# A change to a kernel

A Trainium2 kernel in Tile. Each change is traced through the code before it is run; then its result is given, and at the end why.

## The inputs

From the reference program:

~~~python
D_MODEL = 2048
BATCH = 1
SEQ = 256
DEPTH = 1
CHUNK = 64
EPS = 1e-6
HALF_STEP = 0.5
D_FF = 5632
CONV_DIM = 1024
CONV_WIDTH = 31
RET_HEADS = 4
RET_QK_DIM = 256
RET_V_DIM = 512
RET_QK = RET_HEADS * RET_QK_DIM
RET_V = RET_HEADS * RET_V_DIM
ROPE_BASE = 10000.0
N_MOD_LAYER = 9
IN_COLS = 2 * CONV_DIM + 2 * RET_QK + 2 * RET_V + 2 * D_MODEL
kernel_name = "chunk_causal_conv_retention_hybrid"
_drawn_inputs = setup_inputs
def setup_inputs(seed: int = 0) -> dict:
    key = jax.random.key(seed)
    ks = iter(jax.random.split(key, 32))
    L, D = DEPTH, D_MODEL
    def w(shape, fan_in):
        return jax.random.normal(next(ks), shape, jnp.float32) * (fan_in ** -0.5)
    def gain(shape):
        return 1.0 + 0.05 * jax.random.normal(next(ks), shape, jnp.float32)
    def bias(shape):
        return 0.02 * jax.random.normal(next(ks), shape, jnp.float32)
    return {
        "x": jax.random.normal(next(ks), (BATCH, SEQ, D), jnp.float32),
        "c": jax.random.normal(next(ks), (BATCH, D), jnp.float32),
        "ada_w": w((L, D, N_MOD_LAYER * D), D),
        "ada_b": bias((L, N_MOD_LAYER * D)),
        "ffn1_norm": gain((L, D)),
        "ffn1_w1": w((L, D, D_FF), D),
        "ffn1_w3": w((L, D, D_FF), D),
        "ffn1_w2": w((L, D_FF, D), D_FF),
        "mix_norm": gain((L, D)),
        "w_in": w((L, D, IN_COLS), D),
        "conv_dw_w": w((L, CONV_WIDTH, CONV_DIM), CONV_WIDTH),
        "conv_dw_b": bias((L, CONV_DIM)),
        "conv_ln_g": gain((L, CONV_DIM)),
        "conv_ln_b": bias((L, CONV_DIM)),
        "conv_pw_w": w((L, CONV_DIM, D), CONV_DIM),
        "ret_gn_g": gain((L, RET_V)),
        "ret_gn_b": bias((L, RET_V)),
        "ret_w_o": w((L, RET_V, D), RET_V),
        "w_out": w((L, D, D), D),
        "ffn2_norm": gain((L, D)),
        "ffn2_w1": w((L, D, D_FF), D),
        "ffn2_w3": w((L, D, D_FF), D),
        "ffn2_w2": w((L, D_FF, D), D_FF),
        "final_norm": gain((D,)),
        "ada_f_w": w((D, 2 * D), D),
        "ada_f_b": bias((2 * D,)),
    }
def setup_inputs(seed=0):
    import zlib
    import numpy as np
    out = dict(_drawn_inputs(seed))
    spreads = {}
    factors = {'ffn1_norm': 2.854,
     'conv_dw_b': 8.0,
     'conv_ln_g': 5.811,
     'conv_ln_b': 34.281,
     'ret_gn_g': 4.753,
     'ret_gn_b': 30.437,
     'ffn2_norm': 3.407}
    for name, (base, spread) in spreads.items():
        noise = np.random.default_rng([zlib.crc32(name.encode()), seed]).standard_normal(out[name].shape)
        drawn = base * np.exp(spread * noise) if base else spread * noise
        out[name] = jnp.asarray(drawn.astype(out[name].dtype))
    for name, factor in factors.items():
        out[name] = (out[name] * factor).astype(out[name].dtype)
    return out
~~~

## The kernel

This version passes the check below. Parts that the changes do not touch are left out, as marked.

~~~python
from contextlib import ExitStack
import numpy as np
import concourse.bass as bass
import concourse.tile as tile
from concourse import mybir
from concourse._compat import with_exitstack
F32 = mybir.dt.float32
F32R = mybir.dt.float32r
BF16 = mybir.dt.bfloat16
AF = mybir.ActivationFunctionType
ALU = mybir.AluOpType
P = 128
T = 256
D = 2048
ND = D // P
CONV = 1024
NC = CONV // P
TAPS = 31
PAD = TAPS - 1
H = 4
QK = 256
VD = 512
CHUNK = 64
EPS = 1e-6
S0 = 6
SETS = 4
KCUTS = [[0, 1, 6, 11, 16], [0, 2, 6, 11, 16], [0, 3, 6, 11, 16], [0, 3, 6, 11, 16]]
PACE = 0.9, 0.5
RUN_UP = 6, 5, 8, 20
GROUPS = [28, 16]
WARM = 4, 12
RAW, HI, LO = 4, 5, 5
ADA_FFN1, ADA_GATES, ADA_OUT, ADA_FFN2 = 0.7, 0.35, 0.65, 0.35
TAPS_HEADS, TAPS_GATES = 3.8, 3.2
V_N1, V_NM, V_N2, V_NF = 0, 16, 32, 48
V_AB = 64
V_FB = V_AB + 9 * ND
V_DW = V_FB + 2 * ND
V_DB = V_DW + NC * TAPS
V_LG = V_DB + NC
V_LB = V_LG + NC
V_GG = V_LB + NC
V_GB = V_GG + ND
V_ALL = V_GB + ND
@with_exitstack
def hybrid_layer(ctx, tc, xT, c, vecs, rope, decay, adaT, w13, w13s, w13t, mixs, w2g, w_ab, w_qk, w_v, w_g,
                 w_gc, w_gr, w_pw, w_o, w_out, out):
    nc = tc.nc
    V = nc.vector
    A = nc.scalar
    PE = nc.tensor
    keep = ctx.enter_context(tc.tile_pool(name="keep", bufs=1))
    wp = ctx.enter_context(tc.tile_pool(name="wp", bufs=1))
    dram = ctx.enter_context(tc.tile_pool(name="dram", bufs=1, space=bass.MemoryType.DRAM))
    psum = ctx.enter_context(tc.tile_pool(name="psum", bufs=4, space=bass.MemoryType.PSUM))
    def sb(pool, shape, name, dt=F32, tag=None, bufs=None):
        return pool.tile(shape, dt, name=name, tag=tag or name, bufs=bufs)
    def bank(name="ps"):
        return psum.tile([P, 512], F32, name=name, tag="mm", bufs=8)
    crow = sb(keep, [1, D], "crow", tag="h")
    nc.sync.dma_start(crow, c)
    vec = sb(keep, [P, V_ALL], "vec")
    x = sb(keep, [P, ND, T], "x1", tag="x")
    x_away = dram.tile([P, ND, T], F32, name="x_away")
    pin = tc.keep_in_program_order
    def raw_load(src, n):
        r = wp.tile([P, 2048], F32, name="raw", tag="raw", bufs=RAW)
        nc.sync.dma_start(r[:, :n], src)
        return r
    def ada_load(j, t):
        return raw_load(adaT[(j * ND + t) * P:(j * ND + t + 1) * P, :], D)
    first = [ada_load(1, 0)]
    pin(nc.sync.dma_start(vec, vecs))
    for t in range(0, ND, 4):
        pin(nc.sync.dma_start(x[:, t:t + 4], xT[:, t:t + 4]))
    first.append(ada_load(0, 0))
    ones = sb(keep, [P, P], "ones")
    V.memset(ones, 1.0)
    spare = sb(keep, [P, T], "spare", BF16)
    V.memset(spare, 1.0)
    def run_up(n):
        ps = bank("run_up")
        for i in range(n):
            pin(PE.matmul(ps[:, 0:T], spare[:, 0:P], spare, start=True, stop=True, skip_group_check=True))
    cb = sb(keep, [P, D], "cb")
    def cb_part(u):
        ps = bank("cb_ps")
        pin(PE.matmul(ps, ones[0:1, :], crow[:, u * 512:(u + 1) * 512], start=True, stop=True))
        pin(A.activation(cb[:, u * 512:(u + 1) * 512], ps, AF.Silu))
    mod = sb(keep, [P, 11, ND], "mod")
    half_g = sb(keep, [P, 2, ND], "half_g")
    scale = sb(keep, [P, 4, ND], "scale")
    def apart(pool, name, n):
        if name not in set_apart:
            set_apart.add(name)
            nc.gpsimd.memset(pool.tile([P, n // 4], F32, name=name, tag=name, bufs=1), 0.0)
    set_apart = set()
    def ada_reduce(j, t, r):
        b = V_AB + j * ND + t
        tc.keep_in_program_order(V.tensor_tensor_reduce(r, r, cb, 1.0, vec[:, b:b + 1], op0=ALU.mult, op1=ALU.add,
                                                        accum_out=mod[:, j, t:t + 1]))
        if j in (2, 8):
            V.tensor_scalar(half_g[:, j // 8, t:t + 1], mod[:, j, t:t + 1], 0.5, None, op0=ALU.mult)
        elif j in SCALES:
            n, vn = SCALES[j]
            set_scale(n, j, vn, t, t + 1)
    def set_scale(n, j, vn, lo=0, hi=ND):
        V.scalar_tensor_tensor(out=scale[:, n, lo:hi], in0=mod[:, j, lo:hi], scalar=1.0,
                               in1=vec[:, vn + lo:vn + hi], op0=ALU.add, op1=ALU.mult)
    SCALES = {1: (0, V_N1), 4: (1, V_NM), 7: (2, V_N2), 10: (3, V_NF)}
    ada_todo = [(j, t) for j in (2, 4, 3, 5, 7, 6, 8, 10, 9) for t in range(ND)]
    credit = [0.0]
    ada_there = []
    def ada_ahead():
        if ada_todo:
            j, t = ada_todo.pop(0)
            ada_there.append((j, t, ada_load(j, t)))
    def ada_done():
        while ada_there:
            ada_reduce(*ada_there.pop(0))
    def ada_until(j, t=ND - 1):
        while (j, t) in ada_todo:
            ada_done()
            ada_ahead()
        if (j, t) in [e[:2] for e in ada_there]:
            ada_done()
# ... lines 127 to 129 left out
    later = []
    def after(n, fn):
        later.append([n, fn])
    def tick():
        ada_done()
        credit[0] += rate["ada"]
        if credit[0] >= 1.0:
            credit[0] -= 1.0
            ada_ahead()
        taps_credit[0] += rate["taps"]
        while taps_credit[0] >= 1.0:
            taps_credit[0] -= 1.0
            if taps:
                taps.pop(0)()
        due = []
        for e in later:
            e[0] -= 1
            if e[0] <= 0:
                due.append(e)
        for e in due:
            later.remove(e)
            e[1]()
    def flush_later():
        while later:
            later.sort(key=lambda e: e[0])
            later.pop(0)[1]()
    def prep(src, nk, w, ticks=True, pinned=False):
        n = nk * w
        r = raw_load(src, n)
        hk = (nk + 1) // 2
        got = []
        for k0 in range(0, nk, hk):
            k1 = min(nk, k0 + hk)
            c0, c1 = k0 * w, k1 * w
            apart(wp, "apart_w", 64)
            hi = wp.tile([P, 1024], F32R, name="hi", tag="hi", bufs=HI)
            i = A.copy(hi[:, :c1 - c0], r[:, c0:c1])
            if pinned:
                pin(i)
            lo = wp.tile([P, 1024], F32R, name="lo", tag="lo", bufs=LO)
            apart(wp, "apart_s", 192)
            V.tensor_tensor(lo[:, :c1 - c0], r[:, c0:c1], hi[:, :c1 - c0].bitcast(F32), op=ALU.subtract)
            for k in range(k0, k1):
                b = slice((k - k0) * w, (k - k0 + 1) * w)
                got.append((hi[:, b], lo[:, b], hi))
        if ticks:
            tick()
        return got
    def mm3(o, st, mv, start, stop, skip=False):
        PE.matmul(o, st[0], mv[0], start=start, stop=False, skip_group_check=skip)
        PE.matmul(o, st[0], mv[1], start=False, stop=False, skip_group_check=skip)
        PE.matmul(o, st[1], mv[0], start=False, stop=stop, skip_group_check=skip)
    def by_halves(o, st, mv, stop=False, skip=False):
        for c in (0, P):
            PE.matmul(o[:, c:c + P], st, mv[:, c:c + P], start=False, stop=stop, skip_group_check=skip)
    def gemm(o, w, mv, k0=0, k2=None, anew=False):
        n = len(w)
        if k2 is None:
            k2 = n
        while k0 < k2:
# ... lines 190 to 201 left out
            k0 = k1
    def pair(ws, mv, anew=False):
        ps = bank()
        for u in range(2):
            gemm(ps[:, u * T:(u + 1) * T], ws[u](), mv, anew=anew and u == 0)
        return ps
    def two(ps):
        return ps.rearrange("p (u t) -> p u t", u=2)
    eps = sb(keep, [P, 1], "eps")
    V.memset(eps, EPS)
    idle = sb(keep, [P, 1], "idle")
    ssq = sb(keep, [P, 2, T], "ssq")
    def table(f, seen):
        return A.activation(idle, seen, f, bias=eps[:, 0:1], scale=0.0)
    def warm(n, mv):
        ps = bank("warm")
        for i in range(n):
            PE.matmul(ps[:, 0:P], ones, mv[:, 0:P], start=True, stop=True, skip_group_check=True)
    def rstd_from(sums, n, name, pin=lambda i: i):
        y = sb(keep, [P, T], name + "_y", tag="rs_y")
        w = sb(keep, [P, T], name + "_w", tag="rs_w")
        r = sb(keep, [P, T], name + "_r", tag="rs_r")
        pin(A.activation(y, sums, AF.Abs_reciprocal_sqrt, bias=eps[:, 0:1], scale=1.0 / n))
        pin(V.tensor_scalar(w, sums, -0.5 / n, -0.5 * EPS, op0=ALU.mult, op1=ALU.add))
        pin(V.tensor_tensor(w, w, y, op=ALU.mult))
        pin(V.tensor_tensor(w, w, y, op=ALU.mult))
        pin(V.scalar_tensor_tensor(out=r, in0=w, scalar=1.5, in1=y, op0=ALU.add, op1=ALU.mult))
        return r
    def partition_sums(parts, name):
        ps = bank(name)[:, 0:T]
        for i, p in enumerate(parts):
            PE.matmul(ps, ones, p, start=i == 0, stop=i == len(parts) - 1)
        return ps
    def new_h():
        return sb(keep, [P, ND, 2, T], "h", F32R)
    def bc(r, n):
        return r.unsqueeze(1).to_broadcast([P, n, T])
    def squares(pool, t, tag="sq", bufs=1):
        if t == 0:
            A.activation(ssq, x[:, 0:2], AF.Square)
        else:
            sq = sb(pool, [P, 2, T], "sq", tag=tag, bufs=bufs)
            A.activation(sq, x[:, t:t + 2], AF.Square)
            V.tensor_tensor(ssq, ssq, sq, op=ALU.add)
    class Stream:
        def __init__(self, pool, gate, tags=("sq", "sq1")):
            self.pool, self.gate, self.tags = pool, gate, tags
        def into_x(self, t, ps):
            V.scalar_tensor_tensor(out=x[:, t], in0=ps, scalar=self.gate[:, t:t + 1], in1=x[:, t],
                                   op0=ALU.mult, op1=ALU.add)
        def add(self, t, ps, last=True, store=False):
            for u in range(2):
                self.into_x(t + u, ps[:, u * T:(u + 1) * T])
            if last:
                squares(self.pool, t, self.tags[0])
            if store:
                nc.scalar.dma_start(x_away[:, t:t + 2], x[:, t:t + 2])
        def finish(self, ws, mv, name, store=False, more=True):
            t = ND - 2
            sq = [sb(self.pool, [P, T], "sq1", tag=self.tags[1], bufs=2) for _ in range(2)]
            ps = bank()[:, 0:T]
            gemm(ps, ws[0](), mv)
            V.tensor_tensor(ssq[:, 0], ssq[:, 0], ssq[:, 1], op=ALU.add)
            self.into_x(t, ps)
            A.activation(sq[0], x[:, t], AF.Square)
            V.tensor_tensor(sq[0], sq[0], ssq[:, 0], op=ALU.add)
            ps, sums = bank()[:, 0:T], bank(name)[:, 0:T]
            w = ws[1]()
            gemm(ps, w, mv, 0, len(w) // 2)
            PE.matmul(sums, ones, sq[0], start=True, stop=False)
            gemm(ps, w, mv, len(w) // 2)
            self.into_x(t + 1, ps)
            V.tensor_tensor(sq[1], x[:, t + 1], x[:, t + 1], op=ALU.mult)
            if more:
                warm(WARM[0], ones)
            PE.matmul(sums, ones, sq[1], start=False, stop=True)
            if more:
                warm(WARM[1], sq[1])
            if store:
                nc.scalar.dma_start(x_away[:, t:t + 2], x[:, t:t + 2])
            return rstd_from(sums, D, name)
    def modulated(pool, dst, t, r, n, j, between=None, spare="s"):
        a = sb(pool, [P, T], "xr", tag="g", bufs=2)
        V.tensor_tensor(a, x[:, t], r, op=ALU.mult)
        if between:
            between()
        if t < 2:
            A.activation(dst[:, t, 0], a, AF.Identity, bias=mod[:, j, t:t + 1], scale=scale[:, n, t:t + 1])
            f = sb(pool, [P, T], "hf", tag=spare, bufs=4 if spare == "s" else 1)
            V.tensor_scalar(f, a, scale[:, n, t:t + 1], mod[:, j, t:t + 1], op0=ALU.mult, op1=ALU.add)
            V.tensor_tensor(dst[:, t, 1], f, dst[:, t, 0].bitcast(F32), op=ALU.subtract)
            return
        A.activation(a, a, AF.Identity, bias=mod[:, j, t:t + 1], scale=scale[:, n, t:t + 1])
        A.copy(dst[:, t, 0], a)
        V.tensor_tensor(dst[:, t, 1], a, dst[:, t, 0].bitcast(F32), op=ALU.subtract)
    def normed(pool, r, n, j, spare="s"):
        dst = new_h()
        for t in range(ND):
            modulated(pool, dst, t, r, n, j, spare=spare)
        return [dst[:, t] for t in range(ND)]
    def across_first(w, h, banks):
        for b0 in range(0, 2 * S0, S0):
            for half in range(3):
                for b in range(b0, b0 + S0):
                    pin(PE.matmul(banks[b // 2][:, b % 2 * T:(b % 2 + 1) * T], w[b][half // 2], h[:, half % 2],
                                  start=b % 2 == 0 and half == 0, stop=False, skip_group_check=True))
    def across(w, h, banks, start, stop, anew=False):
        for b in range(2 * S0):
            o = banks[b // 2][:, b % 2 * T:(b % 2 + 1) * T]
            if anew and b == 0:
                PE.matmul(o, w[b][0], h[:, 0], start=start, stop=False, skip_group_check=True)
                by_halves(o, w[b][0], h[:, 1], skip=True)
                by_halves(o, w[b][1], h[:, 0], stop, True)
                continue
            mm3(o, w[b], (h[:, 0], h[:, 1]), start and b % 2 == 0, stop, skip=True)
    def prep_first(src, between):
        n = S0 * P
        r = raw_load(src, 2 * n)
        his, los = [], []
        for u in range(2):
            apart(wp, "apart_w", 64)
            his.append(wp.tile([P, 1024], F32R, name="hi", tag="hi", bufs=HI))
            pin(A.copy(his[u][:, :n], r[:, u * n:(u + 1) * n]))
            los.append(wp.tile([P, 1024], F32R, name="lo", tag="lo", bufs=LO))
            apart(wp, "apart_s", 192)
        between()
        for u in range(2):
            pin(V.tensor_tensor(los[u][:, :n], r[:, u * n:(u + 1) * n], his[u][:, :n].bitcast(F32), op=ALU.subtract))
        return [(his[u][:, b * P:(b + 1) * P], los[u][:, b * P:(b + 1) * P], his[u]) for u in range(2) for b in range(S0)]
    def side_by_side(srcs, h, ks, banks, ticks=True):
        for i, k in enumerate(ks):
            w = prep(srcs[k], 2 * S0, P, ticks)
            across(w, h[k], banks, i == 0, i == len(ks) - 1, i == 1)
    def hidden(pool, s):
        a = sb(pool, [P, T], "a", tag="s", bufs=4)
        A.activation(a, s[:, 0], AF.Silu)
        V.tensor_tensor(a, a, s[:, 1], op=ALU.mult)
        hl = sb(pool, [P, 2, T], "s2", F32R, tag="s2", bufs=GROUPS[0] + 1)
        A.copy(hl[:, 0], a)
        V.tensor_tensor(hl[:, 1], a, hl[:, 0].bitcast(F32), op=ALU.subtract)
        return hl
    def ffn(pool, i, h, s, store, name):
        f0 = 0
        for g, n in enumerate(GROUPS):
            last = g == len(GROUPS) - 1
            begun = f0 + len(s)
            for f in range(begun, f0 + n):
                ps = pair([lambda u=u: prep(w13[i, u, f], ND, P) for u in range(2)], h, f == begun)
                s.append(hidden(pool, two(ps)))
            st = Stream(pool, half_g[:, i])
            cuts = [0, n] if n <= ND else [0, n // 2, n]
            for t in range(0, ND, 2):
                if last and t == ND - 4:
                    table(AF.Abs_reciprocal_sqrt, x[:, t - 1, 0:1])
                    ada_until(9 if i else 3)
                    ada_done()
                    rate["ada"] = 0.0
                ada_until(8 if i else 2, t + 1)
                if last:
                    ada_until(10 if i else 4, t + 1)
                ws = [lambda u=u: [e for a, b in zip(cuts, cuts[1:])
                                   for e in prep(w2g[i][g][t + u, :, a * P:b * P], b - a, P)]
                      for u in range(2)]
                if last and t == ND - 2:
                    return st.finish(ws, s, name, store, i == 0)
                st.add(t, pair(ws, s, t == 0), last, last and store)
            f0 += n
            s = []
    with tc.tile_pool(name="ffn1", bufs=1) as pool:
        hh = new_h()
        sq = [sb(pool, [P, 2, T], "sq", tag="s2", bufs=GROUPS[0] + 1) for _ in range(0, ND, 2)]
        ps = bank("r0")[:, 0:T]
        def square(i, e):
            a = x[:, 2 * i:2 * i + 2]
            pin(A.activation(sq[i], a, AF.Square) if e is A else e.tensor_tensor(sq[i], a, a, op=ALU.mult))
        def join(i, j):
            pin(V.tensor_tensor(sq[i], sq[i], sq[j], op=ALU.add))
        def total(i):
            for u in range(2):
                pin(PE.matmul(ps, ones, sq[i][:, u], start=i == 0 and u == 0, stop=i == 6 and u == 1,
                              skip_group_check=True))
        run_up(RUN_UP[0])
        cb_part(0)
        cb_part(1)
        square(0, A)
        square(1, V)
        join(0, 1)
        cb_part(2)
        square(2, A)
        square(3, V)
        join(2, 3)
        join(0, 2)
        cb_part(3)
        run_up(RUN_UP[1])
        total(0)
        run_up(RUN_UP[2])
        for i in range(4, 8):
            square(i, A)
        pin(table(AF.Abs_reciprocal_sqrt, sq[7][:, 0, 0:1]))
        ada_reduce(1, 0, first[0])
        join(4, 5)
        total(4)
        join(6, 7)
        total(6)
        run_up(RUN_UP[3])
        ada_reduce(0, 0, first[1])
        r = rstd_from(ps, D, "r0", pin)
        h = [hh[:, t] for t in range(ND)]
        def unlock(half):
            t = half // 2
            if t == 0:
                if half:
                    modulated(pool, hh, t, r, 0, 0)
            elif half % 2 == 0:
                ada_reduce(1, t, ada_load(1, t))
            else:
                ada_reduce(0, t, ada_load(0, t))
                modulated(pool, hh, t, r, 0, 0)
        parts = [None] * (SETS * S0)
        s = [None] * (SETS * S0)
        locked = list(range(2 * ND))
        due = 0.0
        units = []
        for g in range(len(KCUTS[0]) - 1):
            units += [(st, k) for st in (range(SETS) if g % 2 == 0 else reversed(range(SETS)))
                      for k in range(KCUTS[st][g], KCUTS[st][g + 1])]
        visits = 0
        ahead = []
        for i, (st, k) in enumerate(units):
            while i and locked and (locked[0] <= 2 * k + 1 or due >= 1.0):
                due = max(0.0, due - 1.0)
                unlock(locked.pop(0))
            due += PACE[0] if i < 11 else PACE[1]
            begins = i == 0 or units[i - 1][0] != st
            ends = i == len(units) - 1 or units[i + 1][0] != st
            if begins:
                banks = [bank() for _ in range(S0)]
            visits += begins
            if i:
                across(ahead.pop() if ahead else prep(w13s[st, k], 2 * S0, P, False), h[k], banks, begins, ends,
                       begins and visits % 2 == 0)
            else:
                w = prep_first(w13s[0, 0], lambda: [unlock(locked.pop(0)) for _ in range(2)])
                ahead.append(prep(w13s[units[1]], 2 * S0, P, False, True))
                across_first(w, h[0], banks)
            for b in range(S0 if ends else 0):
                f = st * S0 + b
                o = two(banks[b])
                if parts[f] is None:
                    parts[f] = sb(pool, [P, 2, T], "part", tag="s2", bufs=GROUPS[0] + 1)
                    A.copy(parts[f], o)
                else:
                    V.tensor_tensor(parts[f], o, parts[f], op=ALU.add)
                if k == ND - 1:
                    s[f] = hidden(pool, parts[f])
        r = ffn(pool, 0, h, s, True, "r1")
        h = normed(pool, r, 1, 3)
    with tc.tile_pool(name="mix", bufs=1) as pool:
        y = sb(pool, [P, NC, PAD + T + 2], "y")
        V.memset(y[:, :, 0:PAD], 0.0)
        acc = sb(pool, [P, NC, T], "acc")
        og = sb(keep, [P, ND, T], "og", tag="x")
        def t512(name):
            return sb(pool, [P, 2, T], name, tag="t512", bufs=3)
        def glu(t, ps):
            g = sb(pool, [P, T], "g", bufs=2)
            A.activation(g, ps[:, T:], AF.Sigmoid)
            V.tensor_tensor(y[:, t, PAD:PAD + T], ps[:, 0:T], g, op=ALU.mult)
            dw = V_DW + t * TAPS
            def tap(k):
                if k == 0:
                    V.tensor_scalar(acc[:, t], y[:, t, 0:T], vec[:, dw:dw + 1], vec[:, V_DB + t:V_DB + t + 1],
                                    op0=ALU.mult, op1=ALU.add)
                else:
                    tc.keep_in_program_order(V.scalar_tensor_tensor(
                        out=acc[:, t], in0=y[:, t, k:k + T], scalar=vec[:, dw + k:dw + k + 1],
                        in1=acc[:, t], op0=ALU.mult, op1=ALU.add))
            taps.extend([lambda k=k: tap(k) for k in range(TAPS)])
        def normal(dst, n, name, done):
            a = sb(pool, [P, 2, T], name + "_a", tag="cs_a", bufs=1)
            V.tensor_tensor(a, dst[:, 0:2], dst[:, 2:4], op=ALU.add)
            for t in range(4, n, 2):
                V.tensor_tensor(a, a, dst[:, t:t + 2], op=ALU.add)
            def centre():
                m = sb(pool, [P, T], name + "_mean", tag="mean", bufs=1)
                A.activation(m, partition_sums([a[:, 0], a[:, 1]], name + "_m"), AF.Copy, scale=1.0 / (n * P))
                for t in range(0, n, 4):
                    V.tensor_tensor(dst[:, t:t + 4], dst[:, t:t + 4], bc(m, 4), op=ALU.subtract)
                b = sb(pool, [P, 2, T], name + "_b", tag="cs_a", bufs=1)
                A.activation(b, dst[:, 0:2], AF.Square)
                for t in range(2, n, 2):
                    q = sb(pool, [P, 2, T], name + "_q", tag="cs_q", bufs=1)
                    A.activation(q, dst[:, t:t + 2], AF.Square)
                    V.tensor_tensor(b, b, q, op=ALU.add)
                after(2, lambda: finish(b))
            def finish(b):
                r = rstd_from(partition_sums([b[:, 0], b[:, 1]], name + "_v"), n * P, name)
                for t in range(0, n, 4):
                    V.tensor_tensor(dst[:, t:t + 4], dst[:, t:t + 4], bc(r, 4), op=ALU.mult)
                done()
            after(2, centre)
        def gate(src, t):
            return pair([lambda u=u: prep(src[t + u], ND, P) for u in range(2)], h, t == 8)
        z = []
        def conv_out():
            rate["ada"] = ADA_OUT
            zs = [sb(pool, [P, NC // 2, 2, T], f"z{i}", F32R, tag="y" if i == 0 else "z1") for i in range(2)]
            for t in range(NC):
                zt = zs[t // 4][:, t % 4]
                A.activation(acc[:, t], acc[:, t], AF.Identity, bias=vec[:, V_LB + t:V_LB + t + 1],
                             scale=vec[:, V_LG + t:V_LG + t + 1])
                g = sb(pool, [P, T], "g", bufs=2)
                A.activation(g, acc[:, t], AF.Sigmoid)
                V.tensor_tensor(acc[:, t], acc[:, t], g, op=ALU.mult)
                A.copy(zt[:, 0], acc[:, t])
                V.tensor_tensor(zt[:, 1], acc[:, t], zt[:, 0].bitcast(F32), op=ALU.subtract)
                z.append(zt)
        with tc.tile_pool(name="mix1", bufs=1) as p1:
            cs = sb(p1, [P, 2, T], "cs")
            nc.sync.dma_start(cs, rope)
            def halves(src, name):
                hi = sb(p1, [P, 2, T], name + "_hi", F32R)
                lo = sb(p1, [P, 2, T], name + "_lo", F32R)
                A.copy(hi, src)
                V.tensor_tensor(lo, src, hi.bitcast(F32), op=ALU.subtract)
                return hi, lo
            def rotary(ps, name):
                a, b, f = t512("rot_a"), t512("rot_b"), t512("rot_f")
                V.tensor_tensor(a, two(ps), bc(cs[:, 0], 2), op=ALU.mult)
                V.tensor_tensor(b, two(ps), bc(cs[:, 1], 2), op=ALU.mult)
                V.tensor_tensor(f[:, 0], a[:, 0], b[:, 1], op=ALU.subtract)
                V.tensor_tensor(f[:, 1], b[:, 0], a[:, 1], op=ALU.add)
                return halves(f, name)
            def q_and_k(hd):
                got = []
                for which in range(2):
                    ps = pair([lambda u=u: prep(w_qk[which, hd, u], ND, P) for u in range(2)], h)
                    got.append(rotary(ps, "qk"[which]))
                return got
            def value(hd):
                banks = bank(), bank()
                for q in range(4):
                    w = prep(w_v[hd, q], 4, VD)
                    for k in range(4):
                        kt = q * 4 + k
                        for tb, b in enumerate(banks):
                            ts = slice(tb * P, (tb + 1) * P)
                            mm3(b, (h[kt][:, 0, ts], h[kt][:, 1, ts]), w[k], kt == 0, kt == ND - 1)
                hi = sb(p1, [P, 2, VD], "v_hi", F32R)
                lo = sb(p1, [P, 2, VD], "v_lo", F32R)
                for tb, b in enumerate(banks):
                    A.copy(hi[:, tb], b)
                    V.tensor_tensor(lo[:, tb], b, hi[:, tb].bitcast(F32), op=ALU.subtract)
                return hi, lo
            def scores(hd, qk):
                (q_hi, q_lo), (k_hi, k_lo) = qk
                dm = sb(p1, [P, 2, T], "dm", bufs=2)
                nc.sync.dma_start(dm, decay[hd])
                ps = bank()
                for m in range(2):
                    ms = slice(m * P, (m + 1) * P)
                    for d in range(2):
                        mm3(ps[:, m * T:(m + 1) * T], (k_hi[:, d, ms], k_lo[:, d, ms]),
                            (q_hi[:, d], q_lo[:, d]), d == 0, d == 1)
                apart(p1, "apart_p", 192)
                sc = t512("sc")
                V.tensor_tensor(sc, two(ps), dm, op=ALU.mult)
                return halves(sc, "p")
            def outputs(hd, v, p):
                oh = og[:, hd * 4:(hd + 1) * 4]
                for e in range(0, 4, 2):
                    ps = bank()
                    for u in range(2):
                        es = slice((e + u) * P, (e + u + 1) * P)
                        for m in range(2):
                            mm3(ps[:, u * T:(u + 1) * T], (v[0][:, m, es], v[1][:, m, es]),
                                (p[0][:, m], p[1][:, m]), m == 0, m == 1)
                    A.copy(oh[:, e:e + 2], two(ps))
                def gain():
                    for e in range(4):
                        t = hd * 4 + e
                        A.activation(oh[:, e], oh[:, e], AF.Identity, bias=vec[:, V_GB + t:V_GB + t + 1],
                                     scale=vec[:, V_GG + t:V_GG + t + 1])
                normal(oh, 4, f"gn{hd}", gain)
            rate["ada"] = 0.0
            banks = [bank() for _ in range(S0)]
            side_by_side(mixs, h, range(ND), banks)
            rate["taps"] = TAPS_HEADS
            qk = [rotary(banks[0], "q")]
            apart(p1, "apart_k", 64)
            qk.append(rotary(banks[1], "k"))
            for t in range(S0 - 2):
                glu(t, banks[2 + t])
            v = value(0)
            for hd in range(H):
                p = scores(hd, qk)
                if hd == 0:
                    for t in range(S0 - 2, NC):
                        glu(t, pair([lambda u=u: prep(w_ab[u, t], ND, P) for u in range(2)], h))
                if hd < H - 1:
                    qk = q_and_k(hd + 1)
                else:
                    ps_g = gate(w_g, 0)
                outputs(hd, v, p)
                if hd < H - 1:
                    v = value(hd + 1)
        with tc.tile_pool(name="mix2", bufs=1) as p2:
            r2 = sb(p2, [P, ND, 2, T], "r2", F32R)
            rate["ada"] = ADA_GATES
            rate["taps"] = TAPS_GATES
            def halved(dst, t, src):
                A.copy(dst[:, t:t + 2, 0], src)
                V.tensor_tensor(dst[:, t:t + 2, 1], src, dst[:, t:t + 2, 0].bitcast(F32), op=ALU.subtract)
# ... lines 615 to 671 left out
    with tc.tile_pool(name="ffn2", bufs=1) as pool:
        rate["ada"] = ADA_FFN2
        banks = [bank() for _ in range(S0)]
# ... lines 675 to 687 left out
def _blocks(w):
    k, n = w.shape
    return np.ascontiguousarray(
        w.reshape(k // P, P, n // P, P).transpose(2, 1, 0, 3).reshape(n // P, P, k))
def _cols(v):
    return np.asarray(v).reshape(-1, P).T
def _rope():
    inv = 10000.0 ** (-np.arange(0, QK, 2, dtype=np.float32) / np.float32(QK))
    ang = np.arange(T, dtype=np.float32)[None, :] * inv.astype(np.float32)[:, None]
    return np.stack([np.cos(ang), np.sin(ang)], axis=1).astype(np.float32)
def _decay():
    i = np.arange(T)
    far = np.abs(i[:, None] - i[None, :]).astype(np.float64)
    seen = (i[:, None] // CHUNK) <= (i[None, :] // CHUNK)
    out = []
    for hd in range(H):
        g = np.log(1.0 - 2.0 ** (-5.0 - hd))
        m = np.where(seen, np.exp(far * g), 0.0) * QK ** -0.5
        out.append(m.reshape(2, P, T).transpose(1, 0, 2))
    return np.ascontiguousarray(np.stack(out).astype(np.float32))
def kernel(**inputs):
# ... lines 709 to 725 left out
    first = w13[0, :, :SETS * S0].reshape(2, SETS, S0, P, ND, P)
    arrays["w13s"] = con(first.transpose(1, 4, 3, 2, 0, 5).reshape(SETS, ND, P, 2 * S0 * P))
    first = w13[1, :, :S0].reshape(2, S0, P, ND, P)
# ... lines 729 to 742 left out
    first = np.concatenate([w_in[cut[1]:cut[1] + 2], w_in[cut[2]:cut[2] + 2],
                            w_in[:2 * NC].reshape(2, NC, P, D)[:, :n].transpose(1, 0, 2, 3).reshape(2 * n, P, D)])
# ... lines 745 to 753 left out
    ap = {n: nc.dram_tensor(f"in_{n}", v.shape, mybir.dt.from_np(v.dtype), kind="ExternalInput").ap()
          for n, v in arrays.items()}
    out = nc.dram_tensor("out_0", (P, ND, T), F32, kind="ExternalOutput").ap()
# ... lines 757 to 763 left out
~~~

## The check

Each version is built for the chip and then run in the instruction-level simulator with its race detector on. The run must end, and the outputs must be finite and agree with the reference within bounds. A version can fail by a data race, a semaphore race, a deadlock, NaN or inf, wrong values, a read of memory that it has not written, or a refusal by the build. The simulator fills memory that was never written with NaN and refuses most reads of bytes that still belong to an earlier tile. Tile gives a tile its slot at its first write; tiles of one tag take their slots in the order in which the code first writes them, while other ready work may be reordered; a deadlock over slots is found when the kernel is built. The race detector takes semaphore waits and drains, with what follows from them, as order. Queue order serves between TensorE's matmuls and transposes, except in the row-tile case below; on another engine it does not order a compute instruction's write after an earlier compute instruction's read, whatever the distance. It also counts as data races, when nothing orders them, two engines on one PSUM bank and 32-partition quadrant, reads included; two matmuls from different row tiles of one tiling mode into one bank and quadrant; and two Pool instructions in which different Q7 cores both read or both write the same 16 partitions, the cores being counted from each operand's start partition. A wait on an engine's compute instruction covers its earlier compute instructions. Most reads of SBUF or PSUM bytes last written under another tensor's name are refused, padding included.

## Change 1, to the kernel above

~~~diff
--- before.py
+++ after.py
@@ -24,13 +24,14 @@
 EPS = 1e-6
 S0 = 6
 SETS = 4
-KCUTS = [[0, 1, 6, 11, 16], [0, 2, 6, 11, 16], [0, 3, 6, 11, 16], [0, 3, 6, 11, 16]]
-PACE = 0.9, 0.5
-RUN_UP = 6, 5, 8, 20
+VISITS = [(0, 0, 1), (1, 0, 1), (2, 0, 2), (3, 0, 3), (0, 1, 4), (1, 1, 5), (2, 2, 6), (3, 3, 8), (0, 4, 9), (1, 5, 11),
+          (2, 6, 12), (3, 8, 16), (0, 9, 16), (1, 11, 16), (2, 12, 16)]
+PACE = 0.65
+RUN_UP = 15, 3, 24
 GROUPS = [28, 16]
 WARM = 4, 12
 RAW, HI, LO = 4, 5, 5
-ADA_FFN1, ADA_GATES, ADA_OUT, ADA_FFN2 = 0.7, 0.35, 0.65, 0.35
+ADA_FFN1, ADA_GATES, ADA_OUT, ADA_FFN2 = 0.55, 0.45, 0.65, 0.35
 TAPS_HEADS, TAPS_GATES = 3.8, 3.2
 V_N1, V_NM, V_N2, V_NF = 0, 16, 32, 48
 V_AB = 64
@@ -57,27 +58,33 @@
         return pool.tile(shape, dt, name=name, tag=tag or name, bufs=bufs)
     def bank(name="ps"):
         return psum.tile([P, 512], F32, name=name, tag="mm", bufs=8)
-    crow = sb(keep, [1, D], "crow", tag="h")
-    nc.sync.dma_start(crow, c)
+    pin = tc.keep_in_program_order
+    ones = sb(keep, [P, P], "ones")
+    spare = sb(keep, [P, T], "spare", BF16)
+    V.memset(spare, 1.0)
+    cpad = sb(keep, [P, D], "cpad", tag="h")
+    V.memset(cpad, 0.0)
+    pin(nc.sync.dma_start(cpad[0:1, :], c))
+    V.memset(ones, 1.0)
     vec = sb(keep, [P, V_ALL], "vec")
     x = sb(keep, [P, ND, T], "x1", tag="x")
     x_away = dram.tile([P, ND, T], F32, name="x_away")
-    pin = tc.keep_in_program_order
-    def raw_load(src, n):
+    def raw_load(src, n, pieces=1):
         r = wp.tile([P, 2048], F32, name="raw", tag="raw", bufs=RAW)
-        nc.sync.dma_start(r[:, :n], src)
+        for u in range(pieces):
+            k = slice(u * n // pieces, (u + 1) * n // pieces)
+            nc.sync.dma_start(r[:, k], src[:, k])
         return r
-    def ada_load(j, t):
-        return raw_load(adaT[(j * ND + t) * P:(j * ND + t + 1) * P, :], D)
+    def ada_load(j, t, pieces=1):
+        return raw_load(adaT[(j * ND + t) * P:(j * ND + t + 1) * P, :], D, pieces)
+    def x_load(t0, t1):
+        for t in range(t0, t1, 4):
+            pin(nc.sync.dma_start(x[:, t:t + 4], xT[:, t:t + 4]))
+    x_load(0, ND // 2)
+    pin(nc.sync.dma_start(vec[:, :V_DW], vecs[:, :V_DW]))
     first = [ada_load(1, 0)]
-    pin(nc.sync.dma_start(vec, vecs))
-    for t in range(0, ND, 4):
-        pin(nc.sync.dma_start(x[:, t:t + 4], xT[:, t:t + 4]))
-    first.append(ada_load(0, 0))
-    ones = sb(keep, [P, P], "ones")
-    V.memset(ones, 1.0)
-    spare = sb(keep, [P, T], "spare", BF16)
-    V.memset(spare, 1.0)
+    x_load(ND // 2, ND)
+    first.append(ada_load(0, 0, 2))
     def run_up(n):
         ps = bank("run_up")
         for i in range(n):
@@ -85,7 +92,7 @@
     cb = sb(keep, [P, D], "cb")
     def cb_part(u):
         ps = bank("cb_ps")
-        pin(PE.matmul(ps, ones[0:1, :], crow[:, u * 512:(u + 1) * 512], start=True, stop=True))
+        pin(PE.matmul(ps, ones, cpad[:, u * 512:(u + 1) * 512], start=True, stop=True))
         pin(A.activation(cb[:, u * 512:(u + 1) * 512], ps, AF.Silu))
     mod = sb(keep, [P, 11, ND], "mod")
     half_g = sb(keep, [P, 2, ND], "half_g")
@@ -95,10 +102,15 @@
             set_apart.add(name)
             nc.gpsimd.memset(pool.tile([P, n // 4], F32, name=name, tag=name, bufs=1), 0.0)
     set_apart = set()
+    half_sum = sb(keep, [P, 1], "half_sum")
+    def ada_piece(j, t, r, piece=0, pieces=1):
+        b = V_AB + j * ND + t
+        k = slice(piece * D // pieces, (piece + 1) * D // pieces)
+        pin(V.tensor_tensor_reduce(r[:, k], r[:, k], cb[:, k], 1.0, half_sum if piece else vec[:, b:b + 1],
+                                   op0=ALU.mult, op1=ALU.add,
+                                   accum_out=half_sum if piece < pieces - 1 else mod[:, j, t:t + 1]))
     def ada_reduce(j, t, r):
-        b = V_AB + j * ND + t
-        tc.keep_in_program_order(V.tensor_tensor_reduce(r, r, cb, 1.0, vec[:, b:b + 1], op0=ALU.mult, op1=ALU.add,
-                                                        accum_out=mod[:, j, t:t + 1]))
+        ada_piece(j, t, r)
         if j in (2, 8):
             V.tensor_scalar(half_g[:, j // 8, t:t + 1], mod[:, j, t:t + 1], 0.5, None, op0=ALU.mult)
         elif j in SCALES:
@@ -223,8 +235,8 @@
         r = sb(keep, [P, T], name + "_r", tag="rs_r")
         pin(A.activation(y, sums, AF.Abs_reciprocal_sqrt, bias=eps[:, 0:1], scale=1.0 / n))
         pin(V.tensor_scalar(w, sums, -0.5 / n, -0.5 * EPS, op0=ALU.mult, op1=ALU.add))
-        pin(V.tensor_tensor(w, w, y, op=ALU.mult))
-        pin(V.tensor_tensor(w, w, y, op=ALU.mult))
+        pin(A.activation(r, y, AF.Square))
+        pin(V.tensor_tensor(w, w, r, op=ALU.mult))
         pin(V.scalar_tensor_tensor(out=r, in0=w, scalar=1.5, in1=y, op0=ALU.add, op1=ALU.mult))
         return r
     def partition_sums(parts, name):
@@ -300,23 +312,22 @@
             modulated(pool, dst, t, r, n, j, spare=spare)
         return [dst[:, t] for t in range(ND)]
     def across_first(w, h, banks):
-        for b0 in range(0, 2 * S0, S0):
-            for half in range(3):
-                for b in range(b0, b0 + S0):
-                    pin(PE.matmul(banks[b // 2][:, b % 2 * T:(b % 2 + 1) * T], w[b][half // 2], h[:, half % 2],
-                                  start=b % 2 == 0 and half == 0, stop=False, skip_group_check=True))
+        for half in range(3):
+            for b in range(2 * S0):
+                pin(PE.matmul(banks[b // 2][:, b % 2 * T:(b % 2 + 1) * T], w[b][half // 2], h[:, half % 2],
+                              start=b % 2 == 0 and half == 0, stop=False, skip_group_check=True))
     def across(w, h, banks, start, stop, anew=False):
         for b in range(2 * S0):
             o = banks[b // 2][:, b % 2 * T:(b % 2 + 1) * T]
             if anew and b == 0:
-                PE.matmul(o, w[b][0], h[:, 0], start=start, stop=False, skip_group_check=True)
-                by_halves(o, w[b][0], h[:, 1], skip=True)
-                by_halves(o, w[b][1], h[:, 0], stop, True)
+                for half in range(2):
+                    by_halves(o, w[b][0], h[:, half], skip=True)
+                PE.matmul(o, w[b][1], h[:, 0], start=False, stop=stop, skip_group_check=True)
                 continue
             mm3(o, w[b], (h[:, 0], h[:, 1]), start and b % 2 == 0, stop, skip=True)
     def prep_first(src, between):
         n = S0 * P
-        r = raw_load(src, 2 * n)
+        r = raw_load(src, 2 * n, 2)
         his, los = [], []
         for u in range(2):
             apart(wp, "apart_w", 64)
@@ -370,7 +381,7 @@
     with tc.tile_pool(name="ffn1", bufs=1) as pool:
         hh = new_h()
         sq = [sb(pool, [P, 2, T], "sq", tag="s2", bufs=GROUPS[0] + 1) for _ in range(0, ND, 2)]
-        ps = bank("r0")[:, 0:T]
+        sums = bank("r0")[:, 0:T]
         def square(i, e):
             a = x[:, 2 * i:2 * i + 2]
             pin(A.activation(sq[i], a, AF.Square) if e is A else e.tensor_tensor(sq[i], a, a, op=ALU.mult))
@@ -378,34 +389,31 @@
             pin(V.tensor_tensor(sq[i], sq[i], sq[j], op=ALU.add))
         def total(i):
             for u in range(2):
-                pin(PE.matmul(ps, ones, sq[i][:, u], start=i == 0 and u == 0, stop=i == 6 and u == 1,
+                pin(PE.matmul(sums, ones, sq[i][:, u], start=i == 0 and u == 0, stop=i == 7 and u == 1,
                               skip_group_check=True))
         run_up(RUN_UP[0])
         cb_part(0)
-        cb_part(1)
         square(0, A)
         square(1, V)
+        cb_part(1)
         join(0, 1)
         cb_part(2)
         square(2, A)
         square(3, V)
+        cb_part(3)
         join(2, 3)
         join(0, 2)
-        cb_part(3)
-        run_up(RUN_UP[1])
+        pin(table(AF.Abs_reciprocal_sqrt, cb[:, D - 1:D]))
         total(0)
+        ada_reduce(1, 0, first[0])
+        for i in range(4, 8):
+            run_up(RUN_UP[1])
+            square(i, A)
+            total(i)
+        for u in range(2):
+            ada_piece(0, 0, first[1], u, 2)
+        r = rstd_from(sums, D, "r0", pin)
         run_up(RUN_UP[2])
-        for i in range(4, 8):
-            square(i, A)
-        pin(table(AF.Abs_reciprocal_sqrt, sq[7][:, 0, 0:1]))
-        ada_reduce(1, 0, first[0])
-        join(4, 5)
-        total(4)
-        join(6, 7)
-        total(6)
-        run_up(RUN_UP[3])
-        ada_reduce(0, 0, first[1])
-        r = rstd_from(ps, D, "r0", pin)
         h = [hh[:, t] for t in range(ND)]
         def unlock(half):
             t = half // 2
@@ -421,29 +429,30 @@
         s = [None] * (SETS * S0)
         locked = list(range(2 * ND))
         due = 0.0
-        units = []
-        for g in range(len(KCUTS[0]) - 1):
-            units += [(st, k) for st in (range(SETS) if g % 2 == 0 else reversed(range(SETS)))
-                      for k in range(KCUTS[st][g], KCUTS[st][g + 1])]
+        units = [(st, k) for st, k0, k1 in VISITS for k in range(k0, k1)]
         visits = 0
-        ahead = []
+        second = False
         for i, (st, k) in enumerate(units):
+            due += PACE
             while i and locked and (locked[0] <= 2 * k + 1 or due >= 1.0):
                 due = max(0.0, due - 1.0)
                 unlock(locked.pop(0))
-            due += PACE[0] if i < 11 else PACE[1]
             begins = i == 0 or units[i - 1][0] != st
             ends = i == len(units) - 1 or units[i + 1][0] != st
             if begins:
                 banks = [bank() for _ in range(S0)]
             visits += begins
-            if i:
-                across(ahead.pop() if ahead else prep(w13s[st, k], 2 * S0, P, False), h[k], banks, begins, ends,
-                       begins and visits % 2 == 0)
+            if not i:
+                w = prep_first(w13s[0, 0], lambda: [unlock(locked.pop(0)) for _ in range(2)])
+                nc.sync.dma_start(vec[:, V_DW:], vecs[:, V_DW:])
+                ahead = prep(w13s[units[1]], 2 * S0, P, False, True)
+                across_first(w, h[0], banks)
             else:
-                w = prep_first(w13s[0, 0], lambda: [unlock(locked.pop(0)) for _ in range(2)])
-                ahead.append(prep(w13s[units[1]], 2 * S0, P, False, True))
-                across_first(w, h[0], banks)
+                w, ahead = ahead or prep(w13s[st, k], 2 * S0, P, False), None
+                across(w, h[k], banks, begins, ends, second and visits % 2 == 0)
+            second = begins
+            if not locked:
+                tick()
             for b in range(S0 if ends else 0):
                 f = st * S0 + b
                 o = two(banks[b])
@@ -477,29 +486,38 @@
                         out=acc[:, t], in0=y[:, t, k:k + T], scalar=vec[:, dw + k:dw + k + 1],
                         in1=acc[:, t], op0=ALU.mult, op1=ALU.add))
             taps.extend([lambda k=k: tap(k) for k in range(TAPS)])
-        def normal(dst, n, name, done):
-            a = sb(pool, [P, 2, T], name + "_a", tag="cs_a", bufs=1)
-            V.tensor_tensor(a, dst[:, 0:2], dst[:, 2:4], op=ALU.add)
-            for t in range(4, n, 2):
-                V.tensor_tensor(a, a, dst[:, t:t + 2], op=ALU.add)
-            def centre():
+        def joined(b):
+            V.tensor_tensor(b[:, 0], b[:, 0], b[:, 1], op=ALU.add)
+            return [b[:, 0]]
+        def normal(dst, n, name, done, centred=False):
+            def mean():
+                a = sb(pool, [P, 2, T], name + "_a", tag="cs_a", bufs=1)
+                V.tensor_tensor(a, dst[:, 0:2], dst[:, 2:4], op=ALU.add)
+                for t in range(4, n, 2):
+                    V.tensor_tensor(a, a, dst[:, t:t + 2], op=ALU.add)
+                a = joined(a)
+                after(2, lambda: centre(a))
+            def centre(a):
                 m = sb(pool, [P, T], name + "_mean", tag="mean", bufs=1)
-                A.activation(m, partition_sums([a[:, 0], a[:, 1]], name + "_m"), AF.Copy, scale=1.0 / (n * P))
+                A.activation(m, partition_sums(a, name + "_m"), AF.Copy, scale=1.0 / (n * P))
                 for t in range(0, n, 4):
                     V.tensor_tensor(dst[:, t:t + 4], dst[:, t:t + 4], bc(m, 4), op=ALU.subtract)
+                variance()
+            def variance():
                 b = sb(pool, [P, 2, T], name + "_b", tag="cs_a", bufs=1)
                 A.activation(b, dst[:, 0:2], AF.Square)
                 for t in range(2, n, 2):
                     q = sb(pool, [P, 2, T], name + "_q", tag="cs_q", bufs=1)
                     A.activation(q, dst[:, t:t + 2], AF.Square)
                     V.tensor_tensor(b, b, q, op=ALU.add)
+                b = joined(b)
                 after(2, lambda: finish(b))
             def finish(b):
-                r = rstd_from(partition_sums([b[:, 0], b[:, 1]], name + "_v"), n * P, name)
+                r = rstd_from(partition_sums(b, name + "_v"), n * P, name)
                 for t in range(0, n, 4):
                     V.tensor_tensor(dst[:, t:t + 4], dst[:, t:t + 4], bc(r, 4), op=ALU.mult)
                 done()
-            after(2, centre)
+            (variance if centred else mean)()
         def gate(src, t):
             return pair([lambda u=u: prep(src[t + u], ND, P) for u in range(2)], h, t == 8)
         z = []
@@ -549,9 +567,13 @@
                             mm3(b, (h[kt][:, 0, ts], h[kt][:, 1, ts]), w[k], kt == 0, kt == ND - 1)
                 hi = sb(p1, [P, 2, VD], "v_hi", F32R)
                 lo = sb(p1, [P, 2, VD], "v_lo", F32R)
+                m = sb(p1, [P, 2, 2], "v_mean", bufs=2)
                 for tb, b in enumerate(banks):
-                    A.copy(hi[:, tb], b)
-                    V.tensor_tensor(lo[:, tb], b, hi[:, tb].bitcast(F32), op=ALU.subtract)
+                    A.activation(t512("v_all"), two(b), AF.Copy, accum_out=m[:, 0, tb:tb + 1])
+                    A.activation(m[:, 1, tb:tb + 1], m[:, 0, tb:tb + 1], AF.Copy, scale=-1.0 / VD)
+                    A.activation(hi[:, tb], b, AF.Identity, bias=m[:, 1, tb:tb + 1])
+                    V.scalar_tensor_tensor(out=lo[:, tb], in0=b, scalar=m[:, 1, tb:tb + 1],
+                                           in1=hi[:, tb].bitcast(F32), op0=ALU.add, op1=ALU.subtract)
                 return hi, lo
             def scores(hd, qk):
                 (q_hi, q_lo), (k_hi, k_lo) = qk
@@ -563,7 +585,7 @@
                     for d in range(2):
                         mm3(ps[:, m * T:(m + 1) * T], (k_hi[:, d, ms], k_lo[:, d, ms]),
                             (q_hi[:, d], q_lo[:, d]), d == 0, d == 1)
-                apart(p1, "apart_p", 192)
+                apart(p1, "apart_p", 128)
                 sc = t512("sc")
                 V.tensor_tensor(sc, two(ps), dm, op=ALU.mult)
                 return halves(sc, "p")
@@ -582,7 +604,7 @@
                         t = hd * 4 + e
                         A.activation(oh[:, e], oh[:, e], AF.Identity, bias=vec[:, V_GB + t:V_GB + t + 1],
                                      scale=vec[:, V_GG + t:V_GG + t + 1])
-                normal(oh, 4, f"gn{hd}", gain)
+                normal(oh, 4, f"gn{hd}", gain, centred=True)
             rate["ada"] = 0.0
             banks = [bank() for _ in range(S0)]
             side_by_side(mixs, h, range(ND), banks)
~~~

### Trace

**1. Inventory, in diff order.**
- Constants: KCUTS becomes VISITS (15 visits); PACE, RUN_UP and ADA rates change.
- Start-up: `crow` [1,D] becomes `cpad` [P,D] under tag "h"; `ones` and `spare` move up; `raw_load` takes pieces; `vec` loads in two parts; `x` loads in two halves.
- `cb_part`: contraction over 128 rows.
- `half_sum` and `ada_piece`: a reduce in two pieces.
- `rstd_from`: Square of y goes into `r`.
- `across_first`: half outermost over 12 regions. `across`: the anew branch loses `start`. `prep_first`: two-piece load.
- ffn1 preamble: `sums` bank, totals 4 to 7 taken singly.
- ffn1 loop: `units` from VISITS, flag `second`, `tick()` once nothing is locked.
- `normal`: joined sums, `centred` path. `value`: `v_mean`, `v_all` (tag t512). `apart_p` 192 becomes 128.

**2. `cpad`.** Does every row have data before `PE.matmul(ps, ones, cpad[...])`? `V.memset(cpad, 0.0)` writes all 128 rows and then the DMA writes row 0. The overlap is a tracked write after write, and the matmul depends on both. Rows 1 to 127 give zeros, so the sum is c. The size is 8 KiB under tag "h", whose larger tile `new_h` is 16·2·256·4 = 32 KiB, so the slot does not grow. `hh` is first written in `modulated`, after every cb_part in code order.

**3. Split loads.** `raw_load(..., 2)` with n = 2048 gives columns 0:1024 and 1024:2048. In `prep_first` n = 1536 gives 0:768 and 768:1536, matching the two halves read. `vec[:, :V_DW]` covers V_N1 to V_FB, all that ffn1 uses. `vec[:, V_DW:]` is issued at i = 0, before any tap or gain in code order. Every byte has a writer.

**4. `ada_piece`.** Piece 0 has scalar `vec[:, b:b+1]` and accum_out `half_sum`. Piece 1 has scalar `half_sum` and accum_out `mod[:, 0, 0:1]`. The Trainium skill's Vector page says that queue order alone leaves a [P,1] scalar stale. The second instruction reads the tile that the first writes, so the tracked dependency supplies the wait. For j = 0 no scale or half_g follows, so skipping `ada_reduce` loses nothing.

**5. `rstd_from`.** w = −0.5(s/n + eps); r = y²; w·r, then (w·r + 1.5)·y. This is the same Newton step with the square taken first. The last instruction reads y and w and overwrites `r`, which w·r has already read. That is a tracked write after read on one engine.

**6. `sums`.** `start` is at i == 0, u == 0, and `stop` at i == 7, u == 1. Squares 0 to 3 are joined into sq[0], and 4 to 7 are totalled singly. All 16 blocks are counted. The run_up calls between use other banks, so their starts do not clear the bits of `sums`.

**7. `across_first`.** For bank 0, b = 0 at half 0 has start=True; b = 1 at half 0 finds its bits clear and overwrites. Halves 1 and 2 accumulate. The terms are (hi,h0), (hi,h1), (lo,h0), which is right. The first visit starts its banks correctly.

**8. The anew branch of `across`.** The new text is `by_halves(o, w[b][0], h[:, half], skip=True)` for both halves, then a matmul with `start=False`. `by_halves` itself passes `start=False`. So region b = 0 never gets start here, and b = 1 computes `start and b % 2 == 0`, which is False. The branch therefore needs another unit to have started the bank. Can `anew` be true on the first unit of a visit? The call passes `second and visits % 2 == 0`, with `second = begins` set at the end of each trip.
- i = 0: unit (0,0). begins = True, visits = 1, then second = True.
- i = 1: unit (1,0), because VISITS begins (0,0,1), (1,0,1). units[0][0] = 0 differs from 1, so begins = True. Six new banks are taken and visits = 2. `second` is still True from i = 0, so anew = True with start = True.

The case occurs: the visit has one unit, `ends` is True, and no later unit could start the bank.

**9. Other visits.** i = 2, unit (2,0): second = True, visits = 3, odd, so anew is False and start is passed. i = 3: still odd. i = 4, unit (3,0): second is False, since i = 3 did not begin. i = 5: visits = 4, anew True, begins False, bank already started. Later visits have at least three units, so a begin never follows a begin. Only i = 1 is faulty.

**10. What bank 0 of visit 2 holds.** The tag "mm" has 8 slots. Before it come run_up, four cb_ps, `sums`, four more run_ups, the last run_up and six banks of visit 1: 17 tiles, so every slot has been used. Each earlier tile wrote columns 0:256 by matmul, which sets those bits. The Trainium skill's PSUM page says a matmul without first_mm adds where the bit is set and overwrites where it is clear. So region b = 0 adds onto the old tile. A run_up holds 128.0 (ones over 128 rows); `sums` holds sums of squares near 2048; a visit 1 bank holds partial products. Where the old tile was 512 columns wide, region b = 1 adds onto stale data as well.

**11. Where it goes.** At `ends`, `A.copy(parts[f], o)` for f = 6 copies the bank. Later visits of st = 1 add to it, and `hidden` takes Silu of column block 0. A Silu argument raised by 128 gives a hidden value tens of times too large in one of 44 blocks, which w2 spreads over all outputs. The values stay finite, since matmul results lay there and no NaN fill does. `skip_group_check=True` stands on these matmuls, so the group check is off. Could it be met as a read of an earlier tile's bytes? The only access to the old bytes is the accumulate inside the matmul's own output; the copy reads bytes just written under the new name. That leaves the refusal a possible but lesser outcome.

**12. `tick()` in ffn1.** It calls `ada_done` and then perhaps `ada_ahead`: one raw slot of 4 is held until the next tick reduces it, and the next `prep` takes another. No slot cycle appears. The rate's initial value is in left-out lines.

**13. `value` and centring.** `v_all` is a scratch written under t512; accum_out goes to `m[:, 0, tb]`, and the scaled negative to `m[:, 1, tb]`, read as bias and scalar. `lo` = b + m − hi with one PSUM input, which is legal. Zero-mean v over 512 channels gives zero-mean outputs per token, so `centred=True` is sound. `v_mean` is 16 bytes a slot, padded to 32, two slots making 64, which offsets the cut of `apart_p`.

**14. `normal`.** `joined` writes b[:, 0] from both halves and returns it; each cs_a tile is consumed by its later step in turn. The conv call is in left-out lines.

**15. Forecast.** The missing start at i = 1 holds on every schedule, because flags and visit list are fixed in Python and every bank has a prior user with bits set in 0:256. It should appear as finite wrong outputs; a refusal of the stale accumulate comes second.

Verdict before the run: it gives wrong values (chance of passing: 4 in 100).

### Result

The version read memory that it had not written, or went out of bounds.

~~~text
RuntimeError: Attempt to read data for psum tensor ps_301 (id: 18) accessed memory that's potentially conflicting with
  - r0_107 (line 60, id: 1)
~~~

## Trying a fix

Steps 8 to 10 found this. `ps_301`, id 18, is the eighteenth `bank` call, hence `banks[0]` of unit (1,0) at i = 1; `r0_107`, id 1, is `sums`, whose bytes the accumulate without start reads. Refused first. The flag must mark only a visit's second unit.

~~~diff
--- before.py
+++ after.py
@@ -451,5 +451,5 @@
                 w, ahead = ahead or prep(w13s[st, k], 2 * S0, P, False), None
                 across(w, h[k], banks, begins, ends, second and visits % 2 == 0)
-            second = begins
+            second = begins and not ends
             if not locked:
                 tick()
~~~

At i = 0 the visit ends at once, so `second` stays False and unit (1,0) takes `mm3` with start on every even region. Every other even visit has at least three units, so its second unit finds the banks started. No tile or byte total changes. The run stopped early, so a later fault in `value`, `normal` or the new ticks may have been hidden; none is seen in the printed lines. Chance of passing: 80 in 100.

The patched version passed the check.

The pass confirms that keeping unit (1,0) out of the anew branch removes the refused read, and that neither `value`, `normal` nor the ticks fails this check; the patched version was not run on a chip. The patch cures the fault and adds no order. It gives up only the halves split in that one-unit visit. Adding `not begins` to the call's condition, or passing `start` to the branch's very first matmul alone, would be other places; a start on the second column half too would clear the first half's bits and lose its first product.

## Why change 1 failed

The PSUM page's rule decides: a matmul without first_mm adds where the bit is set. With the check's refusal of bytes of an earlier tile, that makes the first accumulate likely the refused read; the message names no instruction. Before the change the anew branch opened with `start=start`, so it could safely be a visit's first unit. A chip would be harmed: by the PSUM page it would silently add the stale sums (not run).

The trace in hindsight. Steps 8 to 10 reached the missing start, the right unit and the right bank. Step 11 went wrong: "The only access to the old bytes is the accumulate inside the matmul's own output". It assumed without checking that an accumulate does not count as a read. Where the bit is set, the accumulate needs the old value, and the check refuses a read of bytes that still belong to an earlier tile. That read comes before `A.copy(parts[f], o)` could carry a wrong number anywhere, so the refusal had to rank first in step 15.

Step 10 left the former tenant open among several; the message fixes it as `r0`. With `r0`, region b = 1 overwrites, because `total`'s start cleared the whole bank's bits and its matmuls set only those of columns 0:256. Step 9 holds.

To carry over. When a change drops `start` from a special-case matmul branch, run its condition over the new visit list, one-unit visits first. Under this checker, an unstarted accumulate with `skip_group_check=True` on a reused PSUM slot whose bits are set and whose bytes still belong to the earlier tile is to be forecast as a refused read of the earlier tile, ahead of wrong values.
